# A change to a kernel

A Trainium2 kernel in Tile. Each change is traced through the code before it is run; then its result is given, and at the end why.

## The inputs

From the reference program:

~~~python
D_MODEL = 1024
BATCH = 1
SEQ = 512
DEPTH = 1
CHUNK = 64
Q_BLOCK = 128
HEAD_DIM = 64
N_DIFF_HEADS = 4
N_SB_HEADS = 8
DIFF_WIDTH = N_DIFF_HEADS * 2 * HEAD_DIM
SB_WIDTH = N_SB_HEADS * HEAD_DIM
MIX_WIDTH = DIFF_WIDTH + SB_WIDTH
IN_WIDTH = 3 * MIX_WIDTH
D_FF = 4 * D_MODEL
ROPE_THETA = 10000.0
NORM_EPS = 1e-6
N_MOD = 6
DEPTH_2 = 2
N_MIXERS = 2
EXPAND = 2
D_INNER = EXPAND * D_MODEL
CONV_WIDTH = 31
CONV_IN_PROJ = 3 * D_INNER
RET_HEADS = 4
RET_QK_DIM = D_MODEL // RET_HEADS
RET_V_DIM = D_INNER // RET_HEADS
RET_IN_PROJ = 2 * RET_HEADS * RET_QK_DIM + 2 * D_INNER
CHUNK_2 = 128
ROPE_BASE = 10000.0
EPS = 1e-6
N_CONV_LAYERS = (DEPTH_2 + 1) // 2
N_RET_LAYERS = DEPTH_2 // 2
_first_inputs = second_inputs
_narrow_inputs = second_inputs
M_HEADS = 8
M_DQK = 64
M_DV = 128
M_QK = M_HEADS * M_DQK
M_V = M_HEADS * M_DV
M_CONV = 4
S_HEADDIM = 64
S_INNER = D_MODEL
S_HEADS = S_INNER // S_HEADDIM
S_GROUPS = 4
S_STATE = 128
S_CONV = 4
D_FF_3 = 2752
FFN_CONV = 3
def setup_inputs(seed=0):
    out = dict(first_inputs(seed))
    for name, value in second_inputs(seed + 1).items():
        if name != "x":
            out[name + "_2"] = value
    for name, value in third_inputs(seed + 2).items():
        if name != "x":
            out[name + "_3"] = value
    return out
def setup_inputs(seed=0):
    import zlib
    import numpy as np
    out = dict(_drawn_inputs(seed))
    spreads = {}
    factors = {'mix_norm_g': 3.235, 'lambda_q1': 5.858, 'lambda_k2': 8.0, 'diff_subln_g': 4.43}
    for name, (base, spread) in spreads.items():
        noise = np.random.default_rng([zlib.crc32(name.encode()), seed]).standard_normal(out[name].shape)
        drawn = base * np.exp(spread * noise) if base else spread * noise
        out[name] = __import__('jax').numpy.asarray(drawn.astype(out[name].dtype))
    for name, factor in factors.items():
        out[name] = (out[name] * factor).astype(out[name].dtype)
    return out
~~~

## The kernel

This version passes the check below. Parts that the changes do not touch are left out, as marked.

~~~python
import math
from contextlib import ExitStack
import numpy as np
import concourse.bass as bass
import concourse.tile as tile
from concourse import bacc, mybir
F32 = mybir.dt.float32
F32R = mybir.dt.float32r
I32 = mybir.dt.int32
AF = mybir.ActivationFunctionType
ALU = mybir.AluOpType
AX = mybir.AxisListType
PSUM = bass.MemoryType.PSUM
T = 512
D = 1024
P = 128
EPS = 1e-6
LN_EPS = 1e-5
ALPHA = 2.0 ** 0.25
TRI = (0, 1024, 512, 768)
T0 = (0, 128, 256, 256)
TRIW = 1408
H0, H1, FULL = slice(0, 256), slice(256, 512), slice(0, 512)
def blk(S, L):
    o = TRI[S] + L * P - T0[S]
    return slice(o, o + P)
def tcols(S):
    return slice(TRI[S], TRI[S] + T - T0[S])
class Vecs:
    def __init__(self):
        self.off, self.parts, self.n = {}, [], 0
    def add(self, name, arr):
        a = np.asarray(arr)
        a = a.reshape(-1, P).T
        self.off[name] = (self.n, a.shape[1])
        self.parts.append(a)
        self.n += a.shape[1]
    def array(self):
        return np.ascontiguousarray(np.concatenate(self.parts, axis=1))
def w_t(w):
    k, f = w.shape
    return np.ascontiguousarray(
        w.reshape(k // P, P, f // P, P).transpose(2, 1, 0, 3).reshape(f // P, P, k))
def w_n(w):
    k, f = w.shape
    return np.ascontiguousarray(
        w.reshape(k // 512, 4, P, f // 256, 256).transpose(3, 0, 2, 1, 4).reshape(f // 256, k // 512, P, 1024))
def constants():
    c = {}
    inv = 1.0 / np.power(10000.0, np.arange(0, 64, 2) / 64.0)
    ang = np.arange(T, dtype=np.float32)[None, :] * inv.astype(np.float32)[:, None]
    cos = np.cos(ang.astype(np.float64)).astype(np.float32)
    sin = np.sin(ang.astype(np.float64)).astype(np.float32)
    cos = np.tile(cos, (4, 1))
    sin = np.tile(sin, (4, 1))
    c["rope"] = np.stack([cos * np.float32(0.125), sin * np.float32(0.125), cos, sin]).astype(np.float32)
    idx = np.arange(P)
    sq = np.zeros((7, P, P), np.float32)
    sq[0] = np.eye(P)
    sq[1] = 1.0
    for d in range(P):
        if d % 64 < 32:
            sq[2][d + 32, d] = -1.0
        else:
            sq[2][d - 32, d] = 1.0
    sq[3] = np.where(idx[:, None] >= idx[None, :], -1.0, 0.0)
    sq[4] = -1.0
    sq[5][0, :64] = 1.0
    sq[6][0, 64:] = -1e30
    c["sq"] = np.ascontiguousarray(sq.transpose(1, 0, 2)).reshape(P, 7 * P)
    gam = []
    m = np.arange(T, dtype=np.float64)[None, :] - idx[:, None]
    for h in range(4):
        lg = math.log(1.0 - 2.0 ** (-5.0 - h))
        gam.append(np.where(m >= 0, np.exp(np.maximum(m, 0) * lg), 0.0) / 16.0)
    c["gam"] = np.stack(gam).astype(np.float32)
    return c
def host_arrays(x):
    g = {k: np.asarray(v) for k, v in x.items()}
    a = {}
    a["xT"] = np.ascontiguousarray(g["x"][0].T).reshape(8, P, T)
    a["c"] = np.ascontiguousarray(np.broadcast_to(g["c"].reshape(1, D), (P, D)))
    a["ada"] = np.ascontiguousarray(g["ada_w"][0].T).reshape(48, P, D)
    w = g["w_in"][0]
    a["w1t"] = w_t(np.concatenate([w[:, 0:1024], w[:, 1536:2560]], axis=1))
    a["w1n"] = w_n(w[:, 1024:1536])
    a["w1s"] = np.ascontiguousarray(np.concatenate(
        [w[:, 1536:1664], w[:, 2048:2176], w[:, 0:128], w[:, 512:640], w[:, 2560:3072]], axis=1)).reshape(8, P, D)
    a["w1o"] = w_t(g["w_out"][0])
    a["wf1"] = w_t(g["w_ff1"][0])
    a["wf2"] = np.ascontiguousarray(
        g["w_ff2"][0].reshape(4, 8, P, 8, P).transpose(0, 3, 2, 1, 4).reshape(4, 8, P, D))
    wc = g["conv_w_in_2"][0]
    a["wci"] = w_t(wc)
    a["wco"] = np.ascontiguousarray(g["conv_w_out_2"][0]).reshape(16, P, D)
    wr = g["ret_w_in_2"][0]
    a["wrt"] = w_t(np.concatenate([wr[:, 0:2048], wr[:, 4096:6144]], axis=1))
    a["wrn"] = w_n(wr[:, 2048:4096])
    a["wro"] = np.ascontiguousarray(
        g["ret_w_out_2"][0].reshape(4, 4, P, 4, 2, P).transpose(0, 3, 2, 4, 1, 5).reshape(4, 4, P, D))
    a["pos"] = np.ascontiguousarray(np.broadcast_to(g["positions_2"].reshape(1, T), (P, T)))
    w3 = g["w_in_3"][0]
    gate = np.zeros((D, P), np.float32)
    gate[:, 0:8] = w3[:, 3072:3080]
    gate[:, 32:40] = w3[:, 3080:3088]
    gate[:, 64:80] = w3[:, 6160:6176]
    a["w3t"] = w_t(np.concatenate(
        [gate, w3[:, 0:1024], w3[:, 2048:3072], w3[:, 3088:6160], w3[:, 6176:8224]], axis=1))
    a["w3n"] = w_n(w3[:, 1024:2048])
    for n in ("p_a", "p_b", "w_out"):
        a["w3" + n] = w_t(g[n + "_3"][0])
    def ff(m):
        ga, va = m[..., :2752], m[..., 2752:]
        return np.concatenate([ga[..., :2688], va[..., :2688], ga[..., 2688:], va[..., 2688:]], axis=-1)
    a["wup"] = w_t(ff(g["w_up_3"][0]))
    wd = np.concatenate([g["w_down_3"][0], np.zeros((3072 - 2752, D), np.float32)])
    a["wdn"] = np.ascontiguousarray(
        wd.reshape(3, 8, P, 8, P).transpose(0, 3, 2, 1, 4).reshape(3, 8, P, D))
    v = Vecs()
    gb = np.zeros(P, np.float32)
    gb[0:8], gb[32:40], gb[64:80] = g["m_i_bias_3"], g["m_f_bias_3"], g["s_dt_bias_3"]
    al = np.zeros(P, np.float32)
    al[0:16] = g["s_a_log_3"]
    v.add("gateb", gb)
    v.add("alog", al)
    v.add("sd", np.repeat(g["s_d_3"].reshape(-1), 64))
    v.add("fcw", ff(g["f_conv_w_3"][0]))
    v.add("fcb", ff(g["f_conv_b_3"][0]))
    for n in ("in_ln_g", "in_ln_b", "m_conv_w", "m_conv_b", "m_norm_g", "s_conv_w", "s_conv_b", "s_norm_g",
              "ln1_g", "ln1_b", "ln2_g", "ln2_b"):
        v.add(n, g[n + "_3"])
    v.add("cng", g["conv_norm_2"])
    v.add("dw", g["conv_dw_w_2"])
    v.add("dwb", g["conv_dw_b_2"])
    v.add("clg", g["conv_ln_g_2"])
    v.add("clb", g["conv_ln_b_2"])
    v.add("rng", g["ret_norm_2"])
    v.add("fn2", g["final_norm_2"])
    v.add("invf", np.power(10000.0, -np.arange(128) / 128.0).astype(np.float32))
    v.add("ada_b", g["ada_b"])
    v.add("mixg", g["mix_norm_g"])
    v.add("ffng", g["ffn_norm_g"])
    v.add("fing", g["final_norm_g"])
    v.add("subg", g["diff_subln_g"])
    for n in ("q1", "k1", "q2", "k2"):
        v.add("l" + n, np.broadcast_to(g["lambda_" + n].reshape(1, 64), (P, 64)).T)
    a["vec"] = v.array()
    a.update(constants())
    return a, v.off
class Pair:
    def __init__(self, hi, lo):
        self.hi, self.lo = hi, lo
    def __getitem__(self, i):
        return Pair(self.hi[i], self.lo[i])
class Null:
    def __getattr__(self, n):
        return self
    def __call__(self, *a, **k):
        return self
    def __getitem__(self, i):
        return self
    def __enter__(self):
        return self
    def __exit__(self, *a):
        return False
class Weave:
    def __init__(self):
        self.clk, self.at, self.streams = 0.0, {}, []
    def spawn(self, rank, gen):
        self.streams.append([rank, gen, self.clk, None])
        self.streams.sort(key=lambda s: s[0])
    def mark(self, name, lat=0.0):
        self.at[name] = self.clk + lat
    def run(self):
        while self.streams:
            best, soon = None, None
            for s in self.streams:
                t = s[2]
                if s[3] is not None:
                    if s[3] not in self.at:
                        continue
                    t = max(t, self.at[s[3]])
                if t <= self.clk:
                    best = s
                    break
                soon = t if soon is None else min(soon, t)
            if best is None:
                assert soon is not None, [s[3] for s in self.streams]
                self.clk = soon
                continue
            try:
                y = next(best[1])
            except StopIteration:
                self.streams.remove(best)
                continue
            if isinstance(y, str):
                best[3] = y
            else:
                best[3] = None
                self.clk += y[0]
                best[2] = self.clk + y[1]
class Kern(Weave):
    def __init__(self, tc, ap, off, ctx, order=None):
        super().__init__()
        self.tc, self.nc, self.ap, self.off = tc, tc.nc, ap, off
        self.order, self.log, self.wpos, self.nraw, self.nsplit = order, [], 0, 0, 0
        self.raws, self.wts = {}, {}
        self.last_act = None
        e = ctx.enter_context
        self.cp = e(tc.tile_pool(name="cst", bufs=1))
        self.apool = e(tc.tile_pool(name="act", bufs=NACT))
        self.wraw = e(tc.tile_pool(name="wraw", bufs=NRAW))
        self.whi = e(tc.tile_pool(name="whi", bufs=NHI))
        self.wlo = e(tc.tile_pool(name="wlo", bufs=NHI))
        self.small = e(tc.tile_pool(name="small", bufs=12))
        self.ps = e(tc.tile_pool(name="ps", bufs=5, space=PSUM))
        self.psb = e(tc.tile_pool(name="psb", bufs=1, space=PSUM))
        nc = self.nc
        self.vec = self.cp.tile([P, sum(n for _, n in off.values())], F32, name="vec")
        nc.scalar.dma_start(self.vec, ap["vec"])
        sq = self.cp.tile([P, 7, P], F32, name="sq")
        nc.scalar.dma_start(sq, ap["sq"].rearrange("p (a b) -> p a b", b=P))
        self.ident, self.ones, self.rot = sq[:, 0, :], sq[:, 1, :], sq[:, 2, :]
        sqr = self.cp.tile([P, 4, P], F32R, name="sqr")
        nc.gpsimd.tensor_copy(sqr, sq[:, 3:7, :])
        self.nU, self.nOnes, self.mkA, self.mkB = (sqr[:, i, :] for i in range(4))
    def v(self, name, j=0, n=1):
        o = self.off[name][0]
        return self.vec[:, o + j:o + j + n]
    def a(self, dt=F32, name="a"):
        return self.apool.tile([P, 520], dt, tag="a", name=name)[:, :T]
    def pair(self):
        return Pair(self.a(F32R, "hi"), self.a(F32R, "lo"))
    def bank(self):
        return self.ps.tile([P, T], F32, tag="b", name="b")
    def psbig(self):
        return self.psb.tile([P, 1536], F32, tag="big", name="big")
    def sm(self, n=8):
        return self.small.tile([P, 64], F32, tag="s", name="s")[:, :n]
    def act(self, out, in_, func, **kw):
        self.last_act = self.nc.scalar.activation(out, in_, func, **kw)
        if self.act_after is not None:
            self.nosync(self.last_act, self.act_after)
        return self.last_act
    act_after = None
    pool_lo = True
    def nosync(self, later, first):
        if self.order is None:
            return
        self.tc.add_manual_dep(
            later.ins, first.ins.name,
            mybir.DependencyInfo(mybir.DependencyClass.NoSync, mybir.DependencyReason.DATA),
            reason="activation table")
    def table(self, name):
        t = self.nc.scalar.preload_act_table_set(name)
        if self.last_act is not None:
            self.nosync(t, self.last_act)
        self.act_after = t
    def stt(self, out, a, s, b, o0, o1):
        self.nc.vector.scalar_tensor_tensor(out, a, s, b, op0=o0, op1=o1)
    def tt(self, out, a, b, op):
        self.nc.vector.tensor_tensor(out, a, b, op=op)
    def wload(self, name, *idx, la=None):
        n = 768 if name == "wdn" and idx[0] == 2 else 1024
        if self.order is None:
            self.log.append((name, idx, n))
            return Pair(Null(), Null())
        la = LA if la is None else la
        pos = self.wpos
        assert self.order[pos] == (name, idx, n)
        self.wpos += 1
        while self.nraw < min(pos + 1 + (la + 2 if la else 0), len(self.order)):
            nm, ix, w = self.order[self.nraw]
            raw = self.wraw.tile([P, 1024], F32, tag="raw", name="raw")
            src = self.ap[nm]
            for i in ix:
                src = src[i]
            self.nc.sync.dma_start(raw[:, :w], src[:, :w])
            self.raws[self.nraw] = raw
            self.nraw += 1
        while self.nsplit < min(pos + 1 + la, len(self.order)):
            raw, w = self.raws.pop(self.nsplit), self.order[self.nsplit][2]
            hi = self.whi.tile([P, 1024], F32R, tag="hi", name="hi")
            lo = self.wlo.tile([P, 1024], F32R, tag="lo", name="lo")
            self.act(hi[:, :w], raw[:, :w], AF.Copy)
            eng = self.nc.gpsimd if self.pool_lo else self.nc.vector
            eng.tensor_tensor(lo[:, :w], raw[:, :w], hi.bitcast(F32)[:, :w], op=ALU.subtract)
            self.wts[self.nsplit] = Pair(hi, lo)
            self.nsplit += 1
        return self.wts.pop(pos)
    def mm3(self, out, w, x, first, last, **kw):
        mm = self.nc.tensor.matmul
        mm(out, w.hi, x.hi, start=first, stop=False, **kw)
        mm(out, w.hi, x.lo, start=False, stop=False, **kw)
        mm(out, w.lo, x.hi, start=False, stop=last, **kw)
    def proj(self, ps, w, acts, k0=0, first=True, last=True, cols=FULL, after=None):
        n = len(acts)
        width = cols.stop - cols.start
        t, pe = (0.648 if width == T else 0.339), 0.0
        for k in range(n):
            s = slice((k0 + k) * P, (k0 + k + 1) * P)
            rows = acts[k].rows if hasattr(acts[k], "rows") else slice(0, P)
            self.mm3(ps[:, cols], w[rows, s], acts[k][rows, cols], first and k == 0, last and k == n - 1)
            pe += t
            if k % 2 and k < n - 1:
                yield pe, 0
                pe = 0.0
        if after is not None:
            after()
        yield pe, 0
    def job(self, key, acts, evac):
        ps = self.bank()
        w = self.wload(*key)
        yield from self.proj(ps, w, acts, after=lambda: evac(ps))
    def proj_n(self, wname, ci, acts, evac):
        bs = [self.bank(), self.bank()]
        mm = self.nc.tensor.matmul
        for c in range(2):
            w = self.wload(wname, ci, c)
            for kk in range(4):
                k = 4 * c + kk
                s = slice(kk * 256, kk * 256 + 256)
                for t in range(4):
                    ts = slice(t * P, (t + 1) * P)
                    out = bs[t // 2][:, 256 * (t % 2):256 * (t % 2) + 256]
                    kw = {"skip_group_check": True} if t % 2 else {}
                    mm(out, acts[k].hi[:, ts], w.hi[:, s], start=k == 0 and t % 2 == 0, stop=False, **kw)
                    mm(out, acts[k].hi[:, ts], w.lo[:, s], start=False, stop=False, **kw)
                    mm(out, acts[k].lo[:, ts], w.hi[:, s], start=False, stop=k == 7, **kw)
                if k == 7:
                    for t in range(4):
                        evac(t, bs[t // 2][:, 256 * (t % 2):256 * (t % 2) + 256])
                yield 1.356, 0
    def halved(self, keys, acts, evacs, events):
        n = len(keys)
        ps = [self.bank() for _ in range(n)]
        ws = [self.wload(*k, la=1) for k in keys]
        for i, half in enumerate((H0, H1)):
            yield events[i]
            for k in range(8):
                for j in range(n):
                    self.mm3(ps[j][:, half], ws[j][:, k * P:(k + 1) * P], acts[k][:, half], k == 0, k == 7)
                if k == 7 and i == 1:
                    for j in range(n):
                        evacs[j](ps[j])
                yield 0.339 * n, 0
    def out_gemm(self, wkeys, nf, groups, evac, nh=3, done="out"):
        for f in range(nf - nh):
            ps = self.bank()
            for i, acts in enumerate(groups):
                w = self.wload(*wkeys(f, i))
                last = i == len(groups) - 1
                yield from self.proj(ps, w, acts, first=i == 0, last=last,
                                     after=(lambda f=f, ps=ps: evac(f, ps, FULL)) if last else None)
        fs = range(nf - nh, nf)
        ps = {f: self.bank() for f in fs}
        keep = {}
        for h, half in enumerate((H0, H1)):
            for f in fs:
                for i, acts in enumerate(groups):
                    if len(groups) > 1 or h == 0:
                        keep[f] = self.wload(*wkeys(f, i), la=1)
                    last = i == len(groups) - 1
                    yield from self.proj(
                        ps[f], keep[f], acts, first=i == 0, last=last, cols=half,
                        after=(lambda f=f: evac(f, ps[f][:, half], half)) if last else None)
            self.mark(done + str(h), 1.8)
    def split(self, src, pair=None, scale=None):
        pair = pair or self.pair()
        hif = pair.hi.bitcast(F32)
        if scale is None:
            self.act(pair.hi, src, AF.Copy)
            self.tt(pair.lo, src, hif, ALU.subtract)
        else:
            self.act(pair.hi, src, AF.Copy, scale=scale)
            self.stt(pair.lo, src, scale, hif, ALU.mult, ALU.subtract)
        return pair
    def split_bias(self, u, b, pair):
        self.act(pair.hi, u, AF.Identity, bias=b)
        self.stt(pair.lo, u, b, pair.hi.bitcast(F32), ALU.add, ALU.subtract)
    def add_sq(self, acc, x, first):
        if first:
            self.act(acc, x, AF.Square)
        else:
            s = self.a(name="sq")[:, :x.shape[-1]] if self.order is not None else Null()
            self.act(s, x, AF.Square)
            self.tt(acc, acc, s, ALU.add)
    def sumsq(self, tiles):
        acc = self.a(name="acc")
        for i, t in enumerate(tiles):
            self.add_sq(acc, t, i == 0)
        return acc
    def colsum(self, acc, n):
        ps = self.bank()
        for j in range(n):
            s = slice(j * P, (j + 1) * P)
            self.nc.tensor.matmul(ps[:, s], acc[:, s], self.ones, start=True, stop=True)
        return ps.rearrange("p (a b) -> p a b", b=P)[:, :n, 0]
    def rsqrt_col(self, src, n, width, eps):
        nc = self.nc
        v, y, u = self.sm(n), self.sm(n), self.sm(n)
        yi = y.bitcast(I32)
        nc.vector.tensor_scalar(v, src, 1.0 / width, eps, op0=ALU.mult, op1=ALU.add)
        nc.vector.tensor_scalar(yi, v.bitcast(I32), 1, None, op0=ALU.logical_shift_right)
        nc.vector.tensor_scalar(yi, yi, -1.0, float(0x5F3759DF), op0=ALU.mult, op1=ALU.add)
        for _ in range(3):
            self.tt(u, y, y, ALU.mult)
            self.stt(u, u, -0.5, v, ALU.mult, ALU.mult)
            self.stt(y, u, 1.5, y, ALU.add, ALU.mult)
        return y
    def bcast(self, cols, n=4):
        ps = self.bank()
        for j in range(n):
            self.nc.tensor.matmul(ps[:, j * P:(j + 1) * P], cols[:, j:j + 1].to_broadcast([P, P]), self.ident,
                                  start=True, stop=True)
        return ps[:, :n * P]
    def rms(self, acc, n, width, eps):
        r = self.rsqrt_col(self.colsum(acc, n), n, width, eps)
        yield 0.22 * n, 2.0
        ps = self.bcast(r, n)
        yield 0.33 * n, 0.2
        return ps
# ... lines 423 to 435 left out
    def modulate(self, x, rs, A, S, h, cols):
        for k in range(8):
            u = self.a(name="u")[:, cols]
            self.stt(u, x[k][:, cols], A[:, k:k + 1], rs, ALU.mult, ALU.mult)
            self.split_bias(u, S[:, k:k + 1], h[k][:, cols])
    def scaled(self, x, g, rs, h, cols):
        for k in range(8):
            u = self.a(name="u")[:, cols]
            self.stt(u, x[k][:, cols], g[:, k:k + 1], rs, ALU.mult, ALU.mult)
            self.split(u, h[k][:, cols])
    def trit(self, dt, name):
        return self.tri.tile([P, TRIW], dt, tag="tri", name=name)
    def tri_split(self, src):
        return self.split(src, Pair(self.trit(F32R, "thi"), self.trit(F32R, "tlo")))
    def tri_mask(self, t, strict):
        for S in range(4):
            c = t[:, 768:1024] if S == 3 else t[:, blk(S, S)]
            self.nc.gpsimd.affine_select(c, c, pattern=[[1, 256 if S == 3 else P]], compare_op=ALU.is_ge, fill=0.0,
                                         base=(-1 if strict else 0) - (P if S == 3 else 0), channel_multiplier=-1)
    def tri_scores(self, z, ks, qs):
        n = len(ks)
        for S in range(4):
            kw = {"skip_group_check": True} if S == 3 else {}
            for j in range(n):
                self.mm3(z[:, tcols(S)], ks[j][:, S * P:(S + 1) * P], qs[j][:, T0[S]:T],
                         j == 0 and S != 3, j == n - 1, **kw)
    def tri_pv(self, out, vs, a):
        for S in range(4):
            self.mm3(out[:, T0[S]:T], vs[S], a[:, tcols(S)], S == 0, S == 3)
    def ada(self, i, mod, pool=False):
        raw = self.wraw.tile([P, 1024], F32, tag="raw", name="raw")
        self.nc.sync.dma_start(raw, self.ap["ada"][i])
        if pool:
            self.nc.gpsimd.tensor_tensor(raw, raw, self.cact, op=ALU.mult)
            self.act(raw, raw, AF.Copy, accum_out=mod[:, i:i + 1])
        else:
            self.nc.vector.tensor_tensor_reduce(raw, raw, self.cact, op0=ALU.mult, op1=ALU.add, scale=1.0,
                                                scalar=0.0, accum_out=mod[:, i:i + 1])
    def block1(self, x):
        with self.tc.tile_pool(name="ca", bufs=1) as self.ca, self.tc.tile_pool(name="tri1", bufs=5) as self.tri:
            x1, acc = yield from self.mix1(x)
        yield from self.ff1(x1, acc)
    def mix1(self, x):
        nc = self.nc
        cb = self.ca.tile([P, 1024], F32, name="cact")
# ... lines 481 to 483 left out
        mod = self.cp.tile([P, 48], F32, name="mod")
        A, S = self.cp.tile([P, 8], F32, name="modA"), self.cp.tile([P, 8], F32, name="modS")
        b1 = self.cp.tile([P, 16], F32, name="modb1")
# ... lines 487 to 537 left out
        def ada2():
            for _ in range(2):
                if rest:
                    self.ada(rest.pop(0), mod)
# ... lines 542 to 564 left out
        G = self.cp.tile([P, 16], F32, name="modG")
        self.tt(G[:, 0:8], mod[:, 16:24], self.v("ada_b", 16, 8), ALU.add)
        self.tt(G[:, 8:16], mod[:, 40:48], self.v("ada_b", 40, 8), ALU.add)
        A2, S2 = self.cp.tile([P, 8], F32, name="modA2"), self.cp.tile([P, 8], F32, name="modS2")
# ... lines 569 to 575 left out
        def evac(f, ps, cols):
            self.stt(x1[f][:, cols], ps, G[:, f:f + 1], x[f][:, cols], ALU.mult, ALU.add)
            self.add_sq(acc[:, cols], x1[f][:, cols], f == 0)
# ... lines 579 to 592 left out
    def put(lst, i, x):
        lst[i] = x
    def copy(self, src, scale=1.0):
        t = self.a(name="cp")
        self.act(t, src, AF.Copy, scale=scale)
        return t
    def lambdas(self):
        nc = self.nc
        lam = self.cp.tile([P, 4], F32, name="lam")
# ... lines 602 to 610 left out
        self.g8 = self.cp.tile([P, 1], F32, name="g8")
# ... lines 612 to 615 left out
        def norm(i, half):
            yield "x1_%d" % i
            rs = yield from self.rms(acc[:, half], 2, D, EPS)
            self.modulate(x1, rs, self.A2, self.S2, h, half)
            self.mark("h1_%d" % i, 1.8)
# ... lines 621 to 625 left out
            def relu2(j):
                def f(ps):
                    r = self.a(name="r")
                    self.act(r, ps, AF.Relu)
                    self.tt(r, r, r, ALU.mult)
                    hid[j] = self.split(r)
                return f
# ... lines 633 to 639 left out
            def evac(f, ps, cols):
                self.stt(x1[f][:, cols], ps, self.G[:, 8 + f:9 + f], x1[f][:, cols], ALU.mult, ALU.add)
                if g == 3:
                    self.add_sq(acc2[:, cols], x1[f][:, cols], f == 0)
            yield from self.out_gemm(lambda f, i: ("wf2", g, f), 8, [hid], evac, nh=3 if g == 3 else 0, done="ff%d_" % g)
        self.x, self.acc, self.ev = x1, acc2, "ff3_"
    def norm_pair(self, i, half, ev, x, acc, g1, h, g2, out):
        yield ev + str(i)
        rs = yield from self.rms(acc[:, half], 2, D, EPS)
        acc2 = self.a(name="acc2")
        for f in range(8):
            xf = x[f][:, half]
            self.stt(xf, xf, g1[:, f:f + 1], rs, ALU.mult, ALU.mult)
            self.add_sq(acc2[:, half], xf, f == 0)
        yield 0, 7.0
        rs = yield from self.rms(acc2[:, half], 2, D, EPS)
        self.scaled(x, g2, rs, h, half)
        self.mark(out + str(i), 1.8)
    def sb_stream(self):
        for i in range(4):
            yield "sqk%d" % i
            q, k = self.sqk[i]
            o = self.pair()
            for a in range(2):
                yield from self.sb_head(i, a, q, k, o)
            self.o1[4 + i] = o
            self.mark("o%d" % (4 + i), 3.0)
# ... lines 667 to 689 left out
        at = self.tri_split(e)
# ... lines 691 to 711 left out
    def diff_scores(self, b, q, k):
        nc = self.nc
        L = (b + 1) * P
        W = max(L, 256)
# ... lines 716 to 733 left out
    def diff_head(self, i, q, k):
# ... lines 735 to 739 left out
        for b in range(4):
# ... lines 741 to 753 left out
            yield 0.14 * (b + 1), 1.2
            if ob is None:
                ob = self.bank()
            for S in range(b + 1):
# ... lines 758 to 777 left out
    def conv(self):
# ... lines 779 to 785 left out
        with self.tc.tile_pool(name="conv", bufs=1) as cv:
            self.pads = []
            for i in range(NPAD):
                p = cv.tile([P, 544], F32, name="pad%d" % i)
                nc.gpsimd.memset(p[:, 0:30], 0.0)
                self.pads.append(p)
            self.dwh = cv.tile([P, 31 * 16], F32, name="dwh")
            nc.vector.tensor_scalar(self.dwh, self.v("dw", 0, 31 * 16), 0.5, None, op0=ALU.mult)
            self.c, sz, th = [None] * 16, [None] * 16, [None] * 16
            def eb(i):
                def f(ps):
                    th[i] = self.a(name="th")
                    self.act(th[i], ps, AF.Tanh, scale=0.5)
                return f
            def ea(i):
                def f(ps):
                    self.stt(self.pads[i % NPAD][:, 30:542], th[i], 1.0, ps, ALU.add, ALU.mult)
                    self.mark("u%d" % i, 1.5)
                return f
            def ez(i):
                def f(ps):
                    sz[i] = self.a(name="sz")
                    self.act(sz[i], ps, AF.Silu)
                return f
# ... lines 810 to 834 left out
        def last(f, cols):
            for k in range(12, 16):
                self.mm3(banks[f][:, cols], ws[k - 12][:, f * P:(f + 1) * P], y[k][:, cols], False, k == 15,
                         skip_group_check=cols == H1)
            self.tt(x[f][:, cols], banks[f][:, cols], x[f][:, cols], ALU.add)
            self.add_sq(acc[:, cols], x[f][:, cols], f == 0)
# ... lines 841 to 855 left out
            def w(j):
                return self.dwh[:, j * 16 + i:j * 16 + i + 1]
# ... lines 858 to 877 left out
    def sum_cols(self, ps, t, first, last):
        for j in range(4):
            kw = {"skip_group_check": True} if j else {}
            s = slice(j * P, (j + 1) * P)
            self.nc.tensor.matmul(ps[:, s], t[:, s], self.ones, start=first and j == 0, stop=last, **kw)
    def conv_ln(self, sz):
        nc = self.nc
# ... lines 885 to 939 left out
    def rotary(self, p1, p2, cos, sin):
        a, b = self.a(name="ra"), self.a(name="rb")
        self.tt(a, p1, cos, ALU.mult)
        self.tt(b, p2, sin, ALU.mult)
        self.tt(a, a, b, ALU.subtract)
        c, d = self.a(name="rc"), self.a(name="rd")
        self.tt(c, p1, sin, ALU.mult)
        self.tt(d, p2, cos, ALU.mult)
        self.tt(c, c, d, ALU.add)
        return [self.split(a), self.split(c)]
    def retention(self):
        with self.tc.tile_pool(name="tri2", bufs=5) as self.tri:
            yield from self.ret_main()
# ... lines 953 to 956 left out
        def norm(i, half):
            yield ev + str(i)
            rs = yield from self.rms(acc[:, half], 2, D, EPS)
            self.scaled(x, self.v("rng", 0, 8), rs, h, half)
            self.mark("h4_%d" % i, 1.8)
# ... lines 962 to 965 left out
        def eq(hd, j):
            def f(ps):
                if j % 2 == 0:
                    st[hd, j] = ps
                    return
                dst = self.rq if j < 2 else self.rk
                dst[hd] = self.rotary(st.pop((hd, j - 1)), ps, cos, sin)
                self.mark("rqk%d_%d" % (hd, j // 2), 5.0)
            return f
        key = lambda hd, j: ("wrt", (0 if j < 2 else 8) + 2 * hd + j % 2)
        def vals(hd):
            self.rv[hd] = [self.pair() for _ in range(4)]
            for c in range(2):
                yield from self.proj_n("wrn", 2 * hd + c, h, lambda t, b: self.split(
                    b, self.rv[hd][t][:, 256 * c:256 * c + 256]))
            self.mark("rv%d" % hd, 2.5)
        def gate(hd):
            self.rg[hd] = [None] * 4
            for e in range(4):
                def f(ps, e=e):
                    t = self.a(name="sg")
                    self.act(t, ps, AF.Silu)
                    self.rg[hd][e] = t
                yield from self.job(("wrt", 16 + 4 * hd + e), h, f)
            self.mark("rg%d" % hd, 1.0)
# ... lines 991 to 996 left out
            def fin(f, ps, cols):
                self.tt(x[f][:, cols], ps[:, cols], x[f][:, cols], ALU.add)
                if final:
                    self.add_sq(acc5[:, cols], x[f][:, cols], f == 0)
# ... lines 1001 to 1014 left out
        yield from self.halved([key(0, j) for j in range(3)], h, [eq(0, j) for j in range(3)], ("h4_0", "h4_1"))
# ... lines 1016 to 1066 left out
    def conv_silu2(self, ps, w, b, j, n):
        c, th = self.a(name="c"), self.a(name="th")
        self.act(c, ps, AF.Identity, scale=self.v(w, 3 * n + j), bias=self.v(b, j))
        for tap in (2, 1, 0):
            d = 3 - tap
            self.stt(c[:, d:], ps[:, :T - d], self.v(w, tap * n + j), c[:, d:], ALU.mult, ALU.add)
        self.act(th, c, AF.Tanh, scale=0.5)
        self.stt(c, th, 1.0, c, ALU.add, ALU.mult)
        return c
    def softplus_part(self, x, rows):
        e = self.a(name="e")[:rows]
        self.act(e, x, AF.Abs)
        self.act(e, e, AF.Exp, scale=-1.0)
        self.act(e, e, AF.Ln, bias=1.0)
        return e
    def gates(self, ps):
# ... lines 1083 to 1085 left out
        R = self.a(name="rows")
        nc.gpsimd.memset(R, 0.0)
        M = self.p3.tile([P, T], F32, name="Mrow", tag="mrow")
        nc.gpsimd.memset(M, 0.0)
        self.Mrow = M
        on = self.a(name="on")
# ... lines 1092 to 1122 left out
        col = self.p3.tile([P, 4, P], F32, name="col", tag="col")
# ... lines 1124 to 1129 left out
        B = self.p3.tile([P, 4, 4, 16], F32, name="bias", tag="bias")
        for S in range(4):
            vec.tensor_scalar(B[:, S, 0], col[:, S, 96:112], -1.0, None, op0=ALU.mult)
            for d in range(1, 4 - S):
                J = S + d - 1
# ... lines 1135 to 1138 left out
    def row_bcast(self, r0, r):
        ps = self.bank()
        k = slice(r0, r0 + 32)
        self.nc.tensor.matmul(ps, self.ident[k, r0 + r:r0 + r + 1].to_broadcast([32, P]), self.Mrow[k],
                              start=True, stop=True)
        return ps
    def mlstm_stream(self):
        yield "gates"
        for hd in range(8):
            yield "mqk%d" % (hd // 2)
            yield "mv%d" % (hd // 2)
            yield "mo%d" % hd
            yield from self.mlstm_head(hd)
            self.mark("ha%d" % hd, 2.0)
    def mlstm_head(self, hd):
# ... lines 1154 to 1160 left out
        E = self.trit(F32, "E")
# ... lines 1162 to 1197 left out
    def mamba_stream(self):
        yield "ha7"
        for g in range(4):
            yield "sset%d" % g
            yield from self.mamba_group(g)
            self.mark("hb%d" % g, 3.0)
    def mamba_group(self, g):
        nc = self.nc
        vec = nc.vector
        S_ = self.sset.pop(g)
# ... lines 1208 to 1213 left out
        for t2 in range(2):
            tp = self.bank()
            for s in range(2):
                for j in range(2):
                    S = 2 * t2 + s
# ... lines 1219 to 1255 left out
    def mamba_mix(self, hd, cb):
        rb = self.row_bcast(32, hd)
        E = self.trit(F32, "E")
# ... lines 1259 to 1264 left out
        for S in range(4):
            for d in range(1, 4 - S):
                L = S + d
# ... lines 1268 to 1270 left out
        return self.tri_split(E)
    def half_cols(self, name, n):
        t = self.p3.tile([P, n], F32, name="h" + name, tag="h" + name)
        self.nc.vector.tensor_scalar(t, self.v(name, 0, n), 0.5, None, op0=ALU.mult)
        return t
    def block3(self):
        with self.tc.tile_pool(name="p3", bufs=1) as self.p3, self.tc.tile_pool(name="tri3", bufs=5) as self.tri:
            yield from self.mixers()
        yield from self.ffn3()
    def mixers(self):
        nc = self.nc
        x, acc, ev = self.x, self.acc, self.ev
        self.mg5, self.sg5, self.sd5 = (self.half_cols(n, 8) for n in ("m_norm_g", "s_norm_g", "sd"))
        h = [self.pair() for _ in range(8)]
        def norm(i, half):
            yield ev + str(i)
            rs = yield from self.rms(acc[:, half], 2, D, EPS)
            s = self.a(name="sum")[:, half]
            for f in range(8):
                xf = x[f][:, half]
                self.stt(xf, xf, self.v("fn2", f), rs, ALU.mult, ALU.mult)
                if f == 1:
                    self.tt(s, x[0][:, half], xf, ALU.add)
                elif f > 1:
                    self.tt(s, s, xf, ALU.add)
            yield 0, 7.0
            yield from self.ln(s, x, half, "in_ln", h)
            self.mark("h5_%d" % i, 1.8)
        for i, half in enumerate((H0, H1)):
            self.spawn(0, norm(i, half))
        self.mqk, self.mv, self.mo, self.ha, self.hb, self.sset = {}, {}, {}, [None] * 8, [None] * 8, {}
        for i in range(4):
            self.mqk[i] = [None, None]
        def eqk(pr, j):
            def f(ps):
                self.mqk[pr][j] = self.split(self.conv_silu2(ps, "m_conv_w", "m_conv_b", 4 * j + pr, 8))
                if j:
                    self.mark("mqk%d" % pr, 8.0)
            return f
        def eo(hd):
            def f(ps):
                self.mo[hd] = self.a(name="tho")
                self.act(self.mo[hd], ps, AF.Tanh, scale=0.5)
                self.mark("mo%d" % hd, 1.0)
            return f
        def vals(c):
            vt = [self.apool.tile([P, 520], F32, tag="a", name="v") for _ in range(2)]
            self.mv[c] = vt
            v4 = [t.rearrange("p (t a b) -> p t a b", t=2, b=130) for t in vt]
            for t in v4:
                nc.gpsimd.memset(t[:, :, :, 128:130], 1.0)
            yield from self.proj_n("w3n", c, h, lambda t, b: self.act(
                v4[t // 2][:, t % 2, :, 0:P], b.rearrange("p (a b) -> p a b", b=P), AF.Copy))
            self.mark("mv%d" % c, 2.0)
        self.table("exp_and_others")
        self.spawn(1, self.mlstm_stream())
        self.spawn(1, self.mamba_stream())
        yield from self.halved([("w3t", 0), ("w3t", 1), ("w3t", 5)], h,
                               [lambda ps: self.spawn(0, self.gates(ps)), eqk(0, 0), eqk(0, 1)], ("h5_0", "h5_1"))
        for pr in range(4):
            if pr > 1:
                yield "ha%d" % (2 * pr - 3)
            if pr:
                yield from self.job(("w3t", 1 + pr), h, eqk(pr, 0))
                yield from self.job(("w3t", 5 + pr), h, eqk(pr, 1))
            yield from vals(pr)
            for hd in (2 * pr, 2 * pr + 1):
                yield from self.job(("w3t", 9 + hd), h, eo(hd))
        def sset(g):
            d = self.sset[g] = {"x": [None, None], "z": [None, None]}
            def ebc(n, j):
                def f(ps):
                    d[n] = self.split(self.conv_silu2(ps, "s_conv_w", "s_conv_b", j, 16))
                return f
            def ex(j):
                def f(ps):
                    d["x"][j] = self.conv_silu2(ps, "s_conv_w", "s_conv_b", 2 * g + j, 16)
                return f
            def ez(j):
                def f(ps):
                    z = self.a(name="z")
                    self.act(z, ps, AF.Tanh, scale=0.5)
                    self.stt(z, z, 1.0, ps, ALU.add, ALU.mult)
                    d["z"][j] = z
                return f
            yield from self.job(("w3t", 33 + g), h, ebc("B", 8 + g))
            yield from self.job(("w3t", 37 + g), h, ebc("C", 12 + g))
            for j in range(2):
                yield from self.job(("w3t", 25 + 2 * g + j), h, ex(j))
            for j in range(2):
                yield from self.job(("w3t", 17 + 2 * g + j), h, ez(j))
            self.mark("sset%d" % g, 2.0)
        def gate(i, t):
            return self.job(("w3t", i), h, lambda ps: self.act(t, ps, AF.Tanh, scale=0.5))
        yield from sset(0)
        mg = [self.a(name="mg") for _ in range(8)]
        for f in range(8):
            yield from gate(41 + f, mg[f])
            if f == 0:
                yield "ha7"
            yield from self.job(("w3p_a", f), self.ha,
                                lambda ps, f=f: self.stt(mg[f], mg[f], 1.0, ps, ALU.add, ALU.mult))
            if f == 3:
                yield from sset(1)
        self.ha = None
        for g in (2, 3):
            yield "hb%d" % (g - 2)
            yield from sset(g)
        gb = [self.a(name="gb") for _ in range(8)]
        for f in range(8):
            yield from gate(49 + f, gb[f])
        yield "hb3"
        hm = [None] * 8
        for f in range(8):
            def em(ps, f=f):
                self.stt(gb[f], gb[f], 1.0, ps, ALU.add, ALU.mult)
                self.tt(gb[f], gb[f], mg[f], ALU.add)
                hm[f] = self.split(gb[f], scale=0.5)
            yield from self.job(("w3p_b", f), self.hb, em)
        y = [self.a(name="x4") for _ in range(8)]
        s = self.a(name="sum")
        def evac(f, ps, cols):
            self.residual(y[f][:, cols], ps, h[f][:, cols])
            self.add_sum(s, y, f, cols)
        yield from self.out_gemm(lambda f, i: ("w3w_out", f), 8, [hm], evac, done="x4_")
        self.x, self.acc, self.ev = y, s, "x4_"
    def add_sum(self, s, y, f, cols):
        if f == 1:
            self.tt(s[:, cols], y[0][:, cols], y[1][:, cols], ALU.add)
        elif f > 1:
            self.tt(s[:, cols], s[:, cols], y[f][:, cols], ALU.add)
    def residual(self, out, ps, p):
        self.stt(out, p.hi.bitcast(F32), ALPHA, ps, ALU.mult, ALU.add)
        self.stt(out, p.lo.bitcast(F32), ALPHA, out, ALU.mult, ALU.add)
    def ln(self, s, x, half, name, h):
        sq = yield from self.center(s, x, half, D)
        rs = yield from self.rms(sq, 2, D, LN_EPS)
        self.modulate(x, rs, self.v(name + "_g", 0, 8), self.v(name + "_b", 0, 8), h, half)
    def ffn3(self):
        nc = self.nc
        x, s, ev = self.x, self.acc, self.ev
        self.table("silu_and_others")
        h = [self.pair() for _ in range(8)]
        def norm(i, half):
            yield ev + str(i)
            yield from self.ln(s[:, half], x, half, "ln1", h)
            self.mark("h6_%d" % i, 1.8)
        for i, half in enumerate((H0, H1)):
            self.spawn(0, norm(i, half))
        gate = {}
        y, s2 = [self.a(name="y") for _ in range(8)], self.a(name="sum")
        for g, (chunks, tiles) in enumerate((((0, 1), range(16)), ((2,), range(16, 22)))):
            hid = {j: self.pair() for j in tiles}
            def up(i):
                def f(ps):
                    c = self.a(name="c")
                    self.act(c, ps, AF.Identity, scale=self.v("fcw", 2 * 43 + i), bias=self.v("fcb", i))
                    for tap in (1, 0):
                        d = 2 - tap
                        self.stt(c[:, d:], ps[:, :T - d], self.v("fcw", tap * 43 + i), c[:, d:], ALU.mult, ALU.add)
                    if i < 21:
                        self.act(c, c, AF.Silu)
                        gate[i] = c
                    elif i < 42:
                        self.tt(c, c, gate.pop(i - 21), ALU.mult)
                        self.split(c, hid[i - 21])
                    else:
                        t = self.a(name="c")
                        self.act(t[0:64], c[64:128], AF.Copy)
                        self.act(c[0:64], c[0:64], AF.Silu)
                        self.tt(t[0:64], t[0:64], c[0:64], ALU.mult)
                        self.split(t[0:64], hid[21][0:64])
                        hid[21].rows = slice(0, 64)
                return f
            keys = [i for j in tiles if j < 21 for i in (j, 21 + j)] + ([42] if 21 in tiles else [])
            if g == 0:
                yield from self.halved([("wup", i) for i in keys[:3]], h, [up(i) for i in keys[:3]],
                                       ("h6_0", "h6_1"))
                keys = keys[3:]
            for i in keys:
                yield from self.job(("wup", i), h, up(i))
            def evac(f, ps, cols):
                if g == 0:
                    self.residual(y[f][:, cols], ps, h[f][:, cols])
                else:
                    self.tt(y[f][:, cols], ps, y[f][:, cols], ALU.add)
                    self.add_sum(s2, y, f, cols)
            groups = [[hid[j] for j in tiles if 8 * c <= j < 8 * c + 8] for c in chunks]
            yield from self.out_gemm(lambda f, i: ("wdn", chunks[i], f), 8, groups, evac, nh=3 * g, done="dn%d_" % g)
        def final(i, half):
            yield "dn1_%d" % i
            sq = yield from self.center(s2[:, half], y, half, D)
            rs = yield from self.rms(sq, 2, D, LN_EPS)
            for f in range(8):
                yf = y[f][:, half]
                self.stt(yf, yf, self.v("ln2_g", f), rs, ALU.mult, ALU.mult)
                self.act(yf, yf, AF.Identity, bias=self.v("ln2_b", f))
                nc.sync.dma_start(self.ap["outT"][f][:, half], yf)
        for i, half in enumerate((H0, H1)):
            self.spawn(0, final(i, half))
NACT = 55
NRAW = 4
NHI = 4
LA = 2
NPAD = 3
NPOOL = 11
def run(tc, ap, off, blocks, order):
    with ExitStack() as ctx:
        K = Kern(tc, ap, off, ctx, order)
        def main():
            x = []
            for k in range(8):
                t = K.a(name="x")
                K.nc.scalar.dma_start(t, ap["xT"][k])
                x.append(t)
            if 1 in blocks:
                yield from K.block1(x)
            else:
                K.x, K.acc, K.ev = x, K.sumsq(x), "in"
                K.mark("in0", 3.0)
                K.mark("in1", 3.0)
            if 2 in blocks:
                yield from K.conv()
                yield from K.retention()
            if 3 in blocks:
                yield from K.block3()
            if 3 not in blocks:
                def fin(i, half):
                    yield K.ev + str(i)
                    rs = yield from K.rms(K.acc[:, half], 2, D, EPS)
                    for f in range(8):
                        K.stt(K.x[f][:, half], K.x[f][:, half], K.v("fn2" if 2 in blocks else "fing", f), rs, ALU.mult, ALU.mult)
                        K.nc.sync.dma_start(ap["outT"][f][:, half], K.x[f][:, half])
                for i, half in enumerate((H0, H1)):
                    K.spawn(0, fin(i, half))
        K.spawn(9, main())
        Weave.run(K)
        return K.log
def emit(tc, ap, off, blocks=(1, 2, 3)):
    order = run(Null(), {n: Null() for n in ap}, off, blocks, None)
    run(tc, ap, off, blocks, order)
def kernel(**inputs):
    from concourse.bass_utils import run_bass_kernel_spmd
    arrays, off = host_arrays(inputs)
    nc = bacc.Bacc("TRN2", target_bir_lowering=False, num_devices=1)
    ap = {n: nc.dram_tensor(n, a.shape, mybir.dt.from_np(a.dtype), kind="ExternalInput").ap()
          for n, a in arrays.items()}
    ap["outT"] = nc.dram_tensor("outT", (8, P, T), F32, kind="ExternalOutput").ap()
    with tile.TileContext(nc) as tc:
        emit(tc, ap, off)
    r = run_bass_kernel_spmd(nc, [arrays], core_ids=[0])
    return np.ascontiguousarray(r.results[0]["outT"].reshape(D, T).T).reshape(1, T, D)
~~~

## The check

Each version is built for the chip and then run in the instruction-level simulator with its race detector on. The run must end, and the outputs must be finite and agree with the reference within bounds. A version can fail by a data race, a semaphore race, a deadlock, NaN or inf, wrong values, a read of memory that it has not written, or a refusal by the build. The simulator fills memory that was never written with NaN and refuses most reads of bytes that still belong to an earlier tile. Tile gives a tile its slot at its first write; tiles of one tag take their slots in the order in which the code first writes them, while other ready work may be reordered; a deadlock over slots is found when the kernel is built.

## Change 1, to the kernel above

~~~diff
--- before.py
+++ after.py
@@ -1468,7 +1468,7 @@
                 nc.sync.dma_start(self.ap["outT"][f][:, half], yf)
         for i, half in enumerate((H0, H1)):
             self.spawn(0, final(i, half))
-NACT = 55
+NACT = 48
 NRAW = 4
 NHI = 4
 LA = 2
~~~

### Trace

1. The diff has one hunk: `NACT` goes from 55 to 48. It sets `bufs=NACT` of pool "act" (`self.apool`), tag "a", tiles `[P, 520]`. No PSUM bank, index, shape or instruction changes.

2. Space. A slot is 520 × 4 = 2080 bytes per partition, so seven fewer slots free 14,560 bytes. SBUF use only shrinks, and no refusal for space can follow.

3. Who uses tag "a". `self.a` takes one slot, `self.pair()` two, and `vals` two through `self.apool.tile([P, 520], F32, tag="a", name="v")`. A slot is taken at a tile's first write and returned after its last access. First writes of one tag keep code order. Question: is there a first write that needs a 49th slot while all 48 holders still wait on that write or a later one?

4. `mixers`, loop `self.job(("w3p_b", f), self.hb, em)`. Holders at its start:
- `h`: 8 pairs = 16 slots, read later by `self.residual(y[f][:, cols], ps, h[f][:, cols])`.
- `self.hb`: passed to `proj`, whose `mm3` reads `x.hi` and `x.lo`, so 8 pairs. The lines of `mamba_group` that fill it are left out. The printed makers of activation pairs are `pair()` (tag "a") and `tri_split` (5 slots, too few for 16 tiles), which points to 16 slots.
- `mg` 8 and `gb` 8, all written before this loop.

The sum is 16 + 16 + 8 + 8 = 48.

5. Trip f = 0. The two ops on `gb[0]` work in place, and `self.tt(gb[f], gb[f], mg[f], ALU.add)` is the last read of `mg[0]`, giving 47. `self.split(gb[f], scale=0.5)` writes `hi` (48). Then `self.stt(pair.lo, src, scale, hif, ...)` writes `lo` while reading `gb[0]`, which needs slot 49. Could anything free first? `hb` lives until trip 7 and `h` until `out_gemm`. `mg[1]` frees at the in-place add of trip 1, which takes no new slot and needs only job 1's matmuls, a bank from 5, and weights. With reordering, that can release a slot. So this point is tight but does not prove a deadlock alone. Each trip frees `mg[f]` and `gb[f]` and takes two, so the count stays near 48.

6. Earlier, during `gate(49 + f, gb[f])` in code order beside `mamba_group(3)`. Holders: `h` 16, `mg` 8, finished `hb` of groups 0 to 2 = 12, total 36. `sset(3)` adds B pair 2, C pair 2, `x` 2, `z` 2, total 44. `gb` rises to 8, total 52, before the group's own outputs (`hb[6]`, `hb[7]`, 4 slots) are counted.

7. Order of those writes. `self.mark("sset%d" % g, 2.0)` delays the stream by 2.0 clock units. One gate job costs 8 × 0.648 ≈ 5.2 units, and `act(t, ps, AF.Tanh)` first-writes `gb[f]` at its end. `mamba_stream` has rank 1 against main's 9 and interleaves with later gates at its yields. No `gb` tile frees before `em`, which follows `yield "hb3"` and reads all of `hb`. Every `gb` written in code before the group's last allocation is therefore held across it. At that last allocation the count is 16 + 8 + 15 earlier `hb` tiles + 1 new = 40, plus the source tile being split, plus the `gb` written so far, plus remaining set tiles. With all 8 `gb` written, that is 49 or more. With `z` or `x` tiles and temporaries still live, fewer `gb` suffice. The yields and temporaries of `mamba_group` and `mamba_mix` are left out, so the exact figure cannot be formed.

8. `mg` loop. Holders: `h` 16, `self.ha` 16 until f = 7, set 0 with 8, `mg` rising. At f = 3 `sset(1)` comes: 16 + 16 + 4 `mg` = 36, group 0's tiles or its `hb` outputs at least 4 (40), set 1 with 8 (48). At f = 7: 16 + 16 + 8 `mg` + `hb` 4 = 44, plus group 1's set 8 or its outputs 4 with a source tile. Outputs complete give 48. At `mg[7]`'s first write, `ha` is still needed by job `("w3p_a", 7)`, whose evacuation reads `mg[7]`. A surplus over 48 here may have holders that wait on later-ordered writes.

9. `ffn3`, g = 0. `h` 16 and `gate` 1 stay, and `hid` reaches 32 after tile 15. `split(c, hid[15])`: `h` 16 + 30 earlier `hid` + `c` + `hi` + `lo` = 49, with `gate` already popped. `h` is read by `residual` afterwards and all `hid` are read by `out_gemm`, which needs `hid[15]`. `c` is read by the write of `lo`. `x` and `s` are dead. None of the 48 holders can free before `lo` is written, so slot 49 never comes. Even past that, `y[0]` needs a slot with `h` and `hid` (48) all held until f = 7, whose banks exceed 5 without evacuation. In the 55-slot version `y` grows as `h[f]` frees two per trip, which fits.

10. Weighing. Step 9 gives a slot cycle from printed lines alone, certain on every schedule. Steps 7 and 8 may give the same fault earlier. Races and stale reads cannot arise, since the build finds the slot deadlock before any run. The forecast is a deadlock found at build.

Verdict before the run: it deadlocks (chance of passing: 2 in 100).

### Result

The version deadlocked.

~~~text
DeadlockException: Deadlock detected!
Tile lo_1037 (needed by I-1039, InstTensorScalarPtr from kernel.py::260) is waiting for a slot of tag 'a' of pool 'act' (bufs=48); all of that tag's slots are held by dv_585, dv_586, dv_771, dv_772, e_1015, hi_1036, hi_190, hi_235, hi_280, hi_325, hi_370, hi_415, hi_460, hi_505, hi_563, hi_567, hi_571, hi_575, hi_653, hi_663, hi_679, lo_191, lo_236, lo_281, lo_326, lo_371, lo_416, lo_461, lo_506, lo_564, lo_568, lo_572, lo_576, lo_654, lo_664, lo_680, rope_533, rope_535, rope_537, rope_539, x_85, x_87, x_89, x_91, x_93, x_95, x_97, x_99.
Tile hi_1340 (needed by I-1342, InstActivation from kernel.py::241) is waiting for a slot of tag 'hi' (without tag= or offset=, a tile's tag is its name) of pool 'whi' (bufs=4); all of that tag's slots are held by hi_1049, hi_1146, hi_1256, hi_966.
Tile raw_1587 (needed by I-1588, InstDMACopy from kernel.py::467) is waiting for a slot of tag 'raw' (without tag= or offset=, a tile's tag is its name) of pool 'wraw' (bufs=4); all of that tag's slots are held by raw_1144, raw_1254, raw_1338, raw_1478.
If the tiles on a line above must be live at the same time, raise bufs= for their tag or give some of them another tag.
  line 1519, in kernel: with tile.TileContext(nc) as tc:
~~~

## Why change 1 failed

Another version passed the same check. Against the failing version:

~~~diff
--- before.py
+++ after.py
@@ -189,7 +189,11 @@
                 self.clk = soon
                 continue
             try:
-                y = next(best[1])
+                if best[0] < 9 and self.order is not None and PRI[best[0]]:
+                    with self.tc.high_priority(offset=PRI[best[0]]):
+                        y = next(best[1])
+                else:
+                    y = next(best[1])
             except StopIteration:
                 self.streams.remove(best)
                 continue
@@ -1468,11 +1472,12 @@
                 nc.sync.dma_start(self.ap["outT"][f][:, half], yf)
         for i, half in enumerate((H0, H1)):
             self.spawn(0, final(i, half))
-NACT = 48
+NACT = 55
 NRAW = 4
 NHI = 4
 LA = 2
 NPAD = 3
+PRI = (0,0,0)
 NPOOL = 11
 def run(tc, ap, off, blocks, order):
     with ExitStack() as ctx:
~~~

`NACT = 48` sets `bufs` of pool "act", tag "a". The message gives the rule: a tile waits for a slot while all slots of its tag are held, and tiles that must be live together need more `bufs` or another tag for some of them.

The listed holders add up to 4 `dv` + 1 `e` + 16 `hi` + 15 `lo` + 4 `rope` + 8 `x` = 48. `lo_1037`, written by I-1039, would be the 49th. Its partner `hi_1036` already holds a slot. The instruction type fits `self.stt(pair.lo, src, scale, hif, ...)` in `split`; the printed lines do not show which call it is or what its source is.

The eight `x` tiles are likely the inputs loaded in `run`, which stay held until the `evac` of `mix1` reads `x[f][:, cols]`. With the `rope` tiles this places the stop in the attention of block 1, most of whose allocating lines are left out. The waits of `hi_1340` and `raw_1587` likely follow from it, since weights stay held while their consumers are stalled.

`NACT = 55` cures the fault: the same allocations get enough slots. The other change of the passing version is inert: with `PRI = (0,0,0)` the `high_priority` branch is never taken. `ffn3` would also overflow 48 (not run). `split(c, hid[15])` needs 16 + 30 + 3 = 49, which 55 covers.

On a chip. The build stops while the instructions are being ordered, so no program exists and nothing reaches a chip.

The trace in hindsight. The outcome was reached at the wrong place. Step 9 decided it in `ffn3`, but the build stopped earlier, likely in block 1, which the trace neither counted nor named as left out. Step 9's 49 recounts correctly (not run), and the passing version does not have that fault.

Step 9 is false in "`h[f]` frees two per trip". `h` is read again by `self.job(("wup", i), h, up(i))` for g = 1, so none frees. The count fits because 16 + 32 + `y[0..6]` = 55, and `hid` frees before `y[7]` is written.

Steps 4 to 8 rested on the left-out `mamba_group`, and the result settles none of them.

To carry over. When `bufs` of a tag shared by the whole kernel is lowered, count the live tiles at each phase's peak in program order from the first block. Include the source, `hi` and `lo` of a split, and check every later read before counting a tile as freed.
